# A change to a kernel

A Trainium2 kernel in raw Bass. Each change is traced through the code before it is run; then its result is given, and at the end why.

## The inputs

From the reference program:

~~~python
D_MODEL = 2048
BATCH = 1
SEQ = 256
DEPTH = 1
CHUNK = 64
D_CONV = 1024
CONV_WIDTH = 31
N_HEADS = 16
HEAD_DIM = 64
D_ATTN = N_HEADS * HEAD_DIM
IDX_HEADS = 16
IDX_DIM = 64
TOPK_MAX = 256
Q_BLOCK = 128
N_BRANCH = 2
D_FF = -(-8 * D_MODEL // (3 * 256)) * 256
EPS = 1e-6
SZ_GLU = 2 * D_CONV
SZ_IQ = IDX_HEADS * IDX_DIM
SZ_GATE = N_BRANCH * D_MODEL
OFF_1 = SZ_GLU
OFF_2 = OFF_1 + D_ATTN
OFF_3 = OFF_2 + D_ATTN
OFF_4 = OFF_3 + D_ATTN
OFF_5 = OFF_4 + SZ_IQ
OFF_6 = OFF_5 + IDX_DIM
OFF_7 = OFF_6 + IDX_HEADS
D_IN = OFF_7 + SZ_GATE
MIX_WIDTH = D_MODEL
ATTN_WIDTH = MIX_WIDTH // 2
CONV_WIDTH_2 = MIX_WIDTH - ATTN_WIDTH
N_HEADS_2 = 8
HEAD_DIM_2 = ATTN_WIDTH // N_HEADS_2
QK_DIM = HEAD_DIM_2 // 2
CONV_K = 3
D_FF_2 = ((8 * D_MODEL + 3 * 256 - 1) // (3 * 256)) * 256
N_BUCKETS = 32
MAX_DISTANCE = 128
NORM_EPS = 1e-6
SUBLN_EPS = 1e-5
IN_COLS = 3 * ATTN_WIDTH + 3 * CONV_WIDTH_2
_drawn_inputs = setup_inputs
def setup_inputs(seed=0):
    out = dict(first_inputs(seed))
    for name, value in second_inputs(seed + 1).items():
        if name != "x":
            out[name + "_2"] = value
    return out
def setup_inputs(seed=0):
    import zlib
    import numpy as np
    out = dict(_drawn_inputs(seed))
    spreads = {}
    factors = {'b_conv_ln': 5.285,
     'g_post_ffn': 2.715,
     'lambda_q2_2': 8.0,
     'lambda_k2_2': 8.0,
     'lambda_q1_2': 8.0,
     'lambda_k1_2': 8.0,
     'subln_gain_2': 2.93}
    for name, (base, spread) in spreads.items():
        noise = np.random.default_rng([zlib.crc32(name.encode()), seed]).standard_normal(out[name].shape)
        drawn = base * np.exp(spread * noise) if base else spread * noise
        out[name] = __import__('jax').numpy.asarray(drawn.astype(out[name].dtype))
    for name, factor in factors.items():
        out[name] = (out[name] * factor).astype(out[name].dtype)
    return out
~~~

## The kernel

This version passes the check below. Parts that the changes do not touch are left out, as marked.

~~~python
from collections import namedtuple
import numpy as np
import concourse.bass as bass
from concourse import mybir
T = 256
D = 2048
KW = 31
FCUT = [(0, 24), (24, 20)]
NRAW = 4
NSPL = 3
AHEAD = 2
ACTK = 24
# ... lines 13 to 33 left out
        self.kind, self.j, self.x, self.st = kind, j, x, st
        self.first, self.last, self.apart, self.by = first, last, apart, by
        self.p0 = self.p1 = None
        self.emptied = []
        self.before = None
class Plan:
    def __init__(self):
        self.units, self.pieces, self.chunks = [], [], []
        self.ada_at, self.mark = {}, {}
        self.later, self.owed, self.turn = [], 0.0, 0
        self.ada_no = {}
        self.count = {"ACT": 0, "DVE": 0}
        self.last_of = {}
    def ada(self, queue, n):
        for tag in [queue.pop(0) for _ in range(min(n, len(queue)))]:
            self.ada_no[tag] = len(self.ada_no) + 1
            self.ada_at.setdefault(len(self.pieces), []).append(len(self.units))
            self.units.append(Unit("ada", "w_ada", (tag[0] * 16 + tag[1]) * 128 * 2048, 4, 512, tag, self.ada_no[tag]))
    def chunk(self, kind, j, x, by, st=None, first=True, last=True, apart=False, evictions=2):
# ... lines 53 to 55 left out
        ch = Chunk(kind, j, x, st, first, last, apart, by)
        ch.before = self.last_of.get(st) if first else None
# ... lines 58 to 64 left out
    def mm(self, ch, src, off, kt, n, k0, share=0.0):
        for half in range(2):
            h = kt // 2
            ch.p1 = len(self.pieces)
            ch.p0 = ch.p1 if ch.p0 is None else ch.p0
            self.pieces.append(Piece(len(self.units), half, h, n, ch, range(k0 + half * h, k0 + half * h + h)))
        self.units.append(Unit("mm", src, off, kt, n, None, None))
        self.owed += share
        if self.owed >= 1:
            self.owed -= 1
            self.ada(self.later, 1)
    def three(self, chs, src, blocks):
        order = [(ch, half) for half in range(2) for ch in chs]
        for i, c in enumerate(blocks):
            for half in range(2):
# ... lines 80 to 82 left out
                self.pieces.append(Piece(len(self.units), half, 2, 512, ch, range(2 * h, 2 * h + 2)))
            self.units.append(Unit("mm", src, c * 4 * 128 * 2048, 4, 512, None, None))
            yield i
# ... lines 86 to 91 stand in the diff
    p = Plan()
    early = [(w, c) for c in range(16) for w in (1, 0)]
    p.later += [(2, c) for c in range(16)]
# ... lines 95 to 128 left out
    for j in range(4):
        p.cols(p.chunk("wo", j, "mix", "DVE", apart=j == 3), "w_o", j, range(4), 4, 0.9)
    assert not p.later
    p.later += [(5, c) for c in range(16)]
# ... lines 133 to 140 stand in the diff
        p.cols(p.chunk("v2", j, "g0", "ACT"), "w_in_2", 4 + j, range(4), 4)
    p.here("conv2")
    for j in range(2):
        p.cols(p.chunk("gatec2", j, "g0", "ACT"), "w_in_2", 8 + j, range(4), 4)
# ... lines 145 to 147 left out
    for c in (0, 2):
        two = []
# ... lines 150 to 156 left out
    p.here("end")
    return p
def plan_ffn(p, layer, ext):
# ... lines 160 to 165 stand in the diff
            p.cols(ch, "w_up" + ext, f0 // 4 + c, range(4), 4, 0.25)
        p.here(f"down{layer}{part}")
        for j in range(4):
# ... lines 169 to 177 left out
    def one(self, *step):
        self.n += 1
        assert self(*step)[1] == self.n, (step, self.n)
        return self.sem, 1
class Waits:
    def __init__(self, engine):
        self.engine, self.passed = engine, {}
    def wait_ge(self, sem, value):
        if self.passed.get(sem.name, 0) < value:
            self.passed[sem.name] = value
            self.engine.wait_ge(sem, value)
class Lane:
    def __init__(self):
        self.jobs, self.n = [], 0
    def begin(self, slot, job):
        self.n += 1
        self.jobs.append([slot, self.n, job])
    def slot(self, s):
        for job in sorted(j for j in self.jobs if j[0] <= s):
            try:
                while job[0] <= s:
                    job[0] = s + next(job[2])
            except StopIteration:
                self.jobs.remove(job)
def build(nc, A):
# ... lines 203 to 212 left out
    P = make_plan()
    M = P.mark
    NP = len(P.pieces)
    def sb(name, shape, dt=f32):
        return nc.alloc_sbuf_tensor(name, [128] + shape, dt)
    X = sb("X", [2, D])
# ... lines 219 to 221 left out
    HTh = sb("HTh", [16, T], f32r)
    HTl = sb("HTl", [16, T], f32r)
    GT = sb("GT", [D])
    ident = sb("ident", [128])
# ... lines 226 to 230 left out
    MA = sb("MA", [2, 16])
    MB = sb("MB", [2, 16])
# ... lines 233 to 268 left out
    stg = [at(f"stg{i}", 75776 + 2048 * i, [512]) for i in range(6)]
# ... lines 270 to 281 left out
    RR = SUMS[:, 56:60]
    GROW = at("GROW", 75776 + 2048 * 6, [128])
    assert P0 + 75776 + 2048 * 6 + 512 <= nc.sbuf_usable_end
    bank = [nc.alloc_psum_tensor(f"bank{i}", [128, 512], f32) for i in range(6)]
    both = nc.alloc_psum_tensor("bank67", [128, 2, 512], f32)
    bank += [both[:, 0, :], both[:, 1, :]]
    spare = [0]
    def cols(n):
        spare[0] += n
        assert spare[0] <= 256
        return STT[:, spare[0] - n:spare[0]]
# ... lines 293 to 295 left out
    rr_res = [cols(2) for _ in range(4)]
    rr_mod = cols(2)
    xx, xm_sum, mm_sum, lin = [cols(2) for _ in range(4)]
    xm, mm = cols(8), cols(8)
    junk = PR0[:, :, :].rearrange("p a b -> p (a b)")
    def vec(name, i=0, n=1):
        a, m = vl[name]
        return VECS[:, a + i:a + i + n]
    def r32(ap):
        return ap.bitcast(f32)
    def tri(ap, a):
        return ap.rearrange("p (a b) -> p a b", a=a)
    def cs(j):
        return slice(j * 512, j * 512 + 512)
    def tk(t):
        return slice(t * 128, t * 128 + 128)
    def pair(ap, c):
        return ap[:, c:c + 2, :].rearrange("p a b -> p (a b)")
    S = nc.alloc_semaphore
    raw_in = [S(f"raw{i}_in") for i in range(NRAW)]
    vec_in, lam_in, c_in, row_in, grow_out, rb_in, rd_out, scr_in, bt_in, out_done = [
        S(n) for n in ("vec_in", "lam_in", "c_in", "row_in", "grow_out", "rb_in", "rd_out", "scr_in", "bt_in", "out_done")]
    x_in = [S(f"x{i}_in") for i in range(2)]
    hi_done, lo_done, pe_done, pe_t0 = [S(n) for n in ("hi_done", "lo_done", "pe_done", "pe_t0")]
    emptied = {"ACT": S("act_emptied"), "DVE": S("dve_emptied")}
    ada_done = S("ada_done")
    def steps(name, items):
        return Steps(nc, name, items)
    R = range
# ... lines 325 to 327 left out
    ada_mod = steps("ada_mod", [(4, j) for j in R(4)])
    gr_dve = steps("gr_dve", list(R(2)))
    gr_pe = steps("gr_pe", list(R(2)))
    gr_act = steps("gr_act", list(R(2)))
# ... lines 332 to 356 left out
    ON_ACT = [j % 4 != 3 for j in R(KW)]
# ... lines 358 to 366 left out
    mt_dve = steps("mt_dve", [(j, t) for j in R(4) for t in R(2)])
    sq_act = [steps(f"sq{n}_act", [(j, t) for j in R(4) for t in R(2)]) for n in R(4)]
    late = [(3, 0), (3, 1)]
    times = [steps(f"times{n}_dve", [(j, t) for j in R(3) for t in R(2)] + late) for n in R(4)]
# ... lines 371 to 378 stand in the diff
                                             "mmean0", "msum1", "mmean1", "minv0", "minv1"]))
    res_dve.append(steps("res3_dve", ["sum0", "mean0", "inv0", (0, 0), (1, 0), "sum1", "mean1", (2, 0), "inv1", *TQ[3:]]))
    res_act = [
        steps("res0_act", ["root0", "mroot0", "root1", "mroot1"]),
        steps("res1_act", ["root0", "root1", *QT, "mroot0", "mroot1"]),
        steps("res2_act", ["root0", "root1", *QT, "mroot0", "mroot1"]),
        steps("res3_act", ["root0", "root1"])]
# ... lines 386 to 395 stand in the diff
    f_dve = [steps(f"f{n}_dve", f_items) for n in R(2)]
    TJ2 = [(n, j, t) for n in ("q", "k") for j in R(2) for t in R(2)]
    TJ2 += [("u", 0, 0), ("u", 0, 1), ("g", 0, 0), ("g", 0, 1), ("u", 1, 0), ("u", 1, 1), ("g", 1, 0), ("g", 1, 1)]
    t2_pe = steps("t2_pe", TJ2)
    t2_act = steps("t2_act", [x for x in TJ2 if x[0] != "g"])
    gated = steps("gated_dve", [x for x in TJ2 if x[0] == "g"])
# ... lines 402 to 404 left out
    dif_dve = [steps(f"dif{t}_dve", [(k, g) for g in R(4) for k in
                                     ("l0", "l1", "l2", "l3", "max", "rec", "lm0", "a0", "w0", "lm1", "a1", "w1")]
                     + ["mean", "inv", "norm", "ev0", "lo0", "ev1", "lo1"]) for t in R(2)]
    c2_dve = steps("c2_dve", ["pad", *[(j, c) for c0 in (0, 4) for j in R(3) for c in R(c0, c0 + 4)], "mean", "inv",
# ... lines 409 to 411 left out
    ends = {ch.p1: ch for ch in P.chunks if ch.last}
    aparts = [ch for ch in P.chunks if ch.apart]
    final = {"wo": 0, "out2c": 2}
    last_of = dict(zip((ch.p1 for ch in aparts), range(4)))
    def chunk_of(kind, j):
        return next(ch for ch in P.chunks if ch.kind == kind and ch.j == j and ch.last)
    def empty(kind, j, t):
        ch = chunk_of(kind, j)
# ... lines 420 to 424 left out
    def ada_of(which, c):
        return ada_done, P.ada_no[(which, c)]
    def flat(i):
        return raw[i % NRAW][:, :, :].rearrange("p a b -> p (a b)")
    def piece_aps(p):
        pc = P.pieces[p]
        n = pc.kt * pc.n
        return flat(pc.unit)[:, pc.half * n:pc.half * n + n], whi[p % NSPL][:, 0:n], wlo[p % NSPL][:, 0:n]
# ... lines 433 to 439 stand in the diff
            w.wait_ge(*att_act[0]("hi", k // 2))
            w.wait_ge(*att_act[1]("hi", k // 2))
        elif x == "ct":
# ... lines 443 to 448 stand in the diff
            w.wait_ge(*part_act[1](k))
        elif x == "f1":
            w.wait_ge(*part_act[2](k))
        elif x == "at2":
            w.wait_ge(*dif_act[0](f"hi{k // 4}"))
            w.wait_ge(*dif_act[1](f"hi{k // 4}"))
        elif x == "ct2":
# ... lines 456 to 462 stand in the diff
            w.wait_ge(*att_dve[0]("lo", k // 2))
            w.wait_ge(*att_dve[1]("lo", k // 2))
        elif x == "ct":
# ... lines 466 to 471 stand in the diff
            w.wait_ge(*g_dve[1](k))
        elif x == "f1":
            w.wait_ge(*g_dve[2](k))
        elif x == "at2":
            w.wait_ge(*dif_dve[0](f"lo{k // 4}"))
            w.wait_ge(*dif_dve[1](f"lo{k // 4}"))
        elif x == "ct2":
            w.wait_ge(*c2_dve("lo", k // 2 * 2))
# ... lines 480 to 497 left out
    SUM0 = 163
    def conv_slot(n):
# ... lines 500 to 505 stand in the diff
    def part_before(n, q):
        return 4 * (q - 2) + 3
# ... lines 508 to 550 left out
    def tensor(e):
        w = Waits(e)
        lane = Lane()
        def transposes(dst, src, n):
            for r in R(n):
# ... lines 556 to 561 stand in the diff
            xh, xl = XS[ch.x]
            w.wait_ge(hi_done, s + 1)
            if s == ch.p0 and ch.before:
                w.wait_ge(emptied[ch.before.by], ch.before.emptied[-1])
            if ch.kind == "kiwi":
                o = bank[2 * ch.st][0:80, 0:T]
                for ps in R(3):
                    if ps == 2:
# ... lines 570 to 578 stand in the diff
                return
            if ch.apart and s == ch.p1 - 1:
                half(s, 0)
                return
            if ch.apart and s == ch.p1:
                half(s, 0).then_inc(pe_t0, 1)
                half(s - 1, 1).then_inc(pe_done, 1)
                half(s, 1).then_inc(pe_done, 1)
# ... lines 587 to 602 stand in the diff
                             (lo if ps == 2 else hi)[:, j * 512:j * 512 + 512],
# ... lines 604 to 609 stand in the diff
            for j in R(4):
                e.matmul(bank[j][:, :], ones[0:1, :], CROW[0:1, cs(j)], start=True, stop=True).then_inc(*pro_pe.one(j))
        def xt(c):
            if c >= 4:
                w.wait_ge(*xt_act(c - 4))
            for j in R(4):
                cc, t = c + j // 2, j % 2
                w.wait_ge(x_in[t], 16)
                w.wait_ge(*pro_act(f"dg{t}"))
# ... lines 619 to 672 left out
        def attend(t):
            nk = 128 * (t + 1)
            bs = [bank[7]] if t == 0 else [bank[6], bank[5]]
# ... lines 676 to 724 left out
        def mix_t(j, t):
            b = bank[6 + t]
            w.wait_ge(*mix_dve("add", j, t))
            if j:
                w.wait_ge(*mt_dve(j - 1, t))
            else:
                w.wait_ge(*cv_dve("inv"))
# ... lines 732 to 785 stand in the diff
                w.wait_ge(*(gated(*TJ2[i - 1]) if TJ2[i - 1][0] == "g" else t2_act(*TJ2[i - 1])))
            else:
                w.wait_ge(*g_dve[1](11))
                w.wait_ge(*part_act[1](11))
# ... lines 790 to 869 left out
        lane.begin(SUM0, conv_sums())
        for j in R(4):
# ... lines 872 to 887 stand in the diff
        def copy(dst, src, scale=1.0):
            return e.activation(dst, src, ACT.Copy, scale=scale)
        def split(p):
            src, hi, lo = piece_aps(p)
            arrived(w, P.pieces[p].unit)
            if p >= NSPL:
                w.wait_ge(pe_done, p - NSPL + 1)
            copy(hi, src).then_inc(hi_done, 1)
        def square(junk, src, out):
            return e.activation(junk, src, ACT.Square, accum_out=out)
        def evict(ch, ts=R(2)):
            for t in ts:
# ... lines 900 to 946 left out
                elif ch.kind == "gate":
# ... lines 948 to 952 left out
                    e.activation(SG[:, t, :], B[:, :], ACT.Silu,
                                 scale=RR[:, 2 + t:3 + t] if n else 1.0).then_inc(emptied["ACT"], 1)
# ... lines 955 to 1136 left out
        def root(n, ap, after, name):
            w.wait_ge(*after)
            e.activation(ap, ap, ACT.Sqrt).then_inc(*res_act[n].one(name))
# ... lines 1140 to 1149 left out
        def row_squares(j, t):
            w.wait_ge(*rows_of(0, j, t))
            if (j, t) == (0, 0):
                w.wait_ge(*cv_dve("norm", 1))
            else:
                w.wait_ge(*mm_act(*JT[JT.index((j, t)) - 1]))
            e.activation(junk[:, 0:512], FO[:, t, cs(j)], ACT.Square, scale=D ** -0.5,
                         accum_out=mm[:, 4 * t + j:4 * t + j + 1]).then_inc(*mm_act.one(j, t))
# ... lines 1158 to 1168 left out
            xt_copy(14)
            yield 1
        def sqrt_table():
# ... lines 1172 to 1216 stand in the diff
            w.wait_ge(*f_turn[n](part, c, 15))
            if c == 0:
                w.wait_ge(pe_done, M[f"ffn{n}{part}"])
            copy(ACTh[:, 4 * c:4 * c + 4, :], FT[:, :, :]).then_inc(*f_act[n].one(part, c))
            yield 1
        def t2_job(i):
            name, j, t = TJ2[i]
            w.wait_ge(*t2_pe(name, j, t))
            dst, skip = {"q": (qT, 0), "k": (kT, 0), "u": (u2T, 2)}[name]
            copy(dst[:, 4 * j:4 * j + 4, skip + t * 128:skip + t * 128 + 128], tri(bank[4][:, :], 4)).then_inc(
                *t2_act.one(name, j, t))
            yield 1
# ... lines 1229 to 1290 left out
        e.activation(rr1, ss1, ACT.Sqrt, bias=eps1, scale=1.0 / D).then_inc(*pro_act.one("root"))
# ... lines 1292 to 1321 left out
        for n in R(2):
            lane.begin(GT_SLOT[n] + 1, gate_row(n))
        for j in R(3):
# ... lines 1325 to 1360 stand in the diff
        M_, A_, S_ = ALU.mult, ALU.add, ALU.subtract
        def stt(dst, a, s, b, op0, op1):
            return e.scalar_tensor_tensor(dst, a, s, b, op0, op1)
        def low(p):
            src, hi, lo = piece_aps(p)
            w.wait_ge(hi_done, p + 1)
            e.tensor_tensor(lo, src, r32(hi), S_).then_inc(lo_done, 1)
        def ada(i):
            which, c = P.units[i].tag
            layer = which // 3
            out = (MB, MA, GTC)[which % 3][:, layer, c:c + 1]
            src = flat(i)
            arrived(w, i)
            w.wait_ge(*pro_act("csil", 3))
            w.wait_ge(vec_in, 16)
            e.tensor_tensor_reduce(src, src, CB[:, :], 1.0, vec("bada", which * 16 + c), M_, A_, out).then_inc(ada_done, 1)
# ... lines 1377 to 1403 left out
                e.tensor_tensor(HTl[:, c, :], xT[:, c, :], r32(HTh[:, c, :]), S_).then_inc(*fh_dve.one("lo", c))
# ... lines 1405 to 1415 left out
                e.tensor_tensor(dst, src, GPB[:, cs(j)], M_).then_inc(emptied["DVE"], 1)
            else:
                e.tensor_tensor(src, src, GPB[:, cs(j)], M_).then_inc(*times[n].one(j, t))
        def late(n, t):
            if n in (0, 2):
                times_row(n, 3, t, bank[2 * chunk_of("wo" if n == 0 else "out2c", 3).st + t][:, :])
            else:
                times_row(n, 3, t, FO[:, t, cs(3)])
        def evict(ch, ts=R(2)):
# ... lines 1425 to 1431 left out
                    e.tensor_tensor(VV[:, t, 0:512] if (j, n) == (3, 6) else pt, B, pt, A_).then_inc(emptied["DVE"], 1)
# ... lines 1433 to 1461 left out
                    e.tensor_tensor(FO[:, t, cs(j)], B, FO[:, t, cs(j)], A_).then_inc(emptied["DVE"], 1)
# ... lines 1463 to 1581 left out
            e.tensor_scalar(stg[5][:, 0:T], bank[7][:, 0:T], 1.0 / 1024, EPS, M_, A_).then_inc(*cv_dve.one("mean"))
# ... lines 1583 to 1592 left out
                e.tensor_tensor(CTl[:, c, :], cv[:, c, :], r32(CTh[:, c, :]), S_).then_inc(*cv_dve.one("lo", c))
# ... lines 1594 to 1606 left out
        def add(n, q, t):
            src = (FO, FO, FO2, FO)[n]
            w.wait_ge(*res_dve[n](f"inv{t}"))
            w.wait_ge(*rows_of(n, q, t))
            if n == 0:
                w.wait_ge(x_in[t], 32)
            else:
                w.wait_ge(*res_dve[n - 1](q, t))
            stt(X[:, t, cs(q)], src[:, t, cs(q)], rr_res[n][:, t:t + 1], X[:, t, cs(q)], M_, A_).then_inc(
                *res_dve[n].one(q, t))
        def mean(n, out, k, t, after, name):
            w.wait_ge(*after)
            e.tensor_reduce(out, SUMS[:, 8 * k + 4 * t:8 * k + 4 * t + 4], AX.X, A_).then_inc(
                *res_dve[n].one(f"{name}sum{t}"))
            w.wait_ge(*res_dve[n](f"{name}sum{t}"))
            e.tensor_scalar(out, out, 1.0 / D, EPS, M_, A_).then_inc(*res_dve[n].one(f"{name}mean{t}"))
        def inverse(n, out, t, name):
            w.wait_ge(*res_act[n](f"{name}root{t}"))
            e.reciprocal(out, out).then_inc(*res_dve[n].one(f"{name}inv{t}"))
        def cross(j, t):
            w.wait_ge(*rows_of(0, j, t))
            w.wait_ge(x_in[t], 32)
            if (j, t) != (0, 0):
                w.wait_ge(*xm_dve(*JT[JT.index((j, t)) - 1]))
            e.tensor_tensor_reduce(junk[:, 512:1024], X[:, t, cs(j)], FO[:, t, cs(j)], 2.0 / D, 0.0, M_, A_,
                                   xm[:, 4 * t + j:4 * t + j + 1]).then_inc(*xm_dve.one(j, t))
        def cross_job(j):
            if j == 0:
                e.tensor_scalar(xx, ss1, 1.0 / D, EPS, M_, A_).then_inc(*xx_dve.one("mean"))
# ... lines 1636 to 1638 left out
        def square_mean(t):
            rd, c = res_dve[0], slice(t, t + 1)
            w.wait_ge(*xm_dve(3, t))
            e.tensor_reduce(xm_sum[:, c], xm[:, 4 * t:4 * t + 4], AX.X, A_).then_inc(*rd.one(f"xsum{t}"))
            w.wait_ge(*mm_act(3, t))
            e.tensor_reduce(mm_sum[:, c], mm[:, 4 * t:4 * t + 4], AX.X, A_).then_inc(*rd.one(f"msum{t}"))
            w.wait_ge(*rd(f"inv{t}"))
            w.wait_ge(*rd(f"msum{t}"))
            stt(lin[:, c], mm_sum[:, c], rr_res[0][:, c], xm_sum[:, c], M_, A_).then_inc(*rd.one(f"lin{t}"))
            w.wait_ge(*rd(f"lin{t}"))
            w.wait_ge(*xx_dve("mean"))
# ... lines 1650 to 1691 stand in the diff
                    w.wait_ge(*m_dve("full", c + 1))
                    e.tensor_tensor(pair(HTl, c), sg[:, :], r32(pair(HTh, c)), S_).then_inc(*m_dve.one("lo", c))
# ... lines 1694 to 1718 stand in the diff
                inverse(n, RR[:, 2 * n - 2 + t:2 * n - 1 + t], t, "m")
        def turned(n, part, c, ops):
            before = f_items.index((part, c)) - 1
            for t in R(2):
                w.wait_ge(*empty("up", (n, part, c), t))
            if before >= 0:
                w.wait_ge(*f_act[n](*f_items[before]))
                w.wait_ge(*f_dve[n](*f_items[before]))
# ... lines 1727 to 1775 left out
            e.tensor_scalar(sums, sums, 1.0 / 128, 1e-5, M_, A_).then_inc(*dd.one("mean"))
# ... lines 1777 to 1819 left out
        def conv2():
            w.wait_ge(*c2_pe("sum"))
            w.wait_ge(*t2_pe("u", 1, 1))
            e.tensor_scalar(stg[2][:, 0:T], bank[7][:, 0:T], 1.0 / 1024, EPS, M_, A_).then_inc(*c2_dve.one("mean"))
# ... lines 1824 to 1882 left out
        for j in R(2):
            lane.begin(M["conv2"] + 24 * j + 19, taps(4 * j))
            for t in R(2):
# ... lines 1886 to 1899 stand in the diff
                    if s == 2:
                        for _ in first_h(1):
                            pass
# ... lines 1903 to 1909 stand in the diff
    def gpsimd(e):
        w = Waits(e)
        e.memset(ident[:, :], 0.0).then_inc(*pro_pool.one("zero"))
        w.wait_ge(*pro_pool("zero"))
        e.affine_select(out=ident[:, :], in_=ident[:, :], compare_op=ALU.not_equal, fill=1.0, base=0,
                        pattern=[[-1, 128]], channel_multiplier=1).then_inc(*pro_pool.one("ident"))
# ... lines 1916 to 1938 left out
def arrays_of(inp):
    g = {k: np.asarray(v) for k, v in inp.items()}
    w_in = g["w_in"][0]
    vec = {
# ... lines 1943 to 1965 left out
    blocks = out["w_in"].reshape(-1, 128, 4, 512)
    a, b, c = [blocks[4 * i].copy() for i in FIRST[:3]]
    for i, two in zip(FIRST[:3], [(a[:, :2], b[:, :2]), (c[:, :2], a[:, 2:]), (b[:, 2:], c[:, 2:])]):
        blocks[4 * i] = np.concatenate(two, axis=1)
    out["w_kiwi"] = w_in[:, 6144:6224].reshape(16, 128, 80).transpose(1, 0, 2).reshape(-1)
    out["w_in_2"] = tiles(g["w_in_2"][0])
# ... lines 1972 to 1994 left out
~~~

## The check

Each version is built for the chip and then run in the instruction-level simulator with its race detector on. The run must end, and the outputs must be finite and agree with the reference within bounds. A version can fail by a data race, a semaphore race, a deadlock, NaN or inf, wrong values, a read of memory that it has not written, or a refusal by the build. The simulator fills memory that was never written with NaN and refuses most reads of bytes that still belong to an earlier tile.

## Change 1, to the kernel above

~~~diff
--- before.py
+++ after.py
@@ -86,6 +86,10 @@
     def cols(self, ch, src, c, kgs, nkg, share=0.0):
         for i, g in enumerate(kgs):
             self.mm(ch, src, (c * nkg + g) * 128 * 2048, 4, 512, 4 * i, share)
+    def two(self, chs, srcs, nkg):
+        for g in range(nkg):
+            for ch, (src, c) in zip(chs, srcs):
+                self.mm(ch, src, (c * nkg + g) * 128 * 2048, 4, 512, 4 * g)
     def here(self, name):
         self.mark[name] = len(self.pieces)
 def make_plan():
@@ -133,8 +137,7 @@
     plan_ffn(p, 0, "")
     assert not p.later
     p.here("in2")
-    for j in range(2):
-        p.cols(p.chunk("q2", j, "g0", "ACT"), "w_in_2", j, range(4), 4)
+    p.two([p.chunk("q2", j, "g0", "ACT") for j in range(2)], [("w_in_2", j) for j in range(2)], 4)
     for j in range(2):
         p.cols(p.chunk("k2", j, "g0", "ACT"), "w_in_2", 2 + j, range(4), 4)
     for j in range(2):
@@ -160,6 +163,11 @@
     for part, (f0, fn) in enumerate(FCUT):
         p.here(f"ffn{layer}{part}")
         for c in range(fn // 4):
+            if part == 0 and c == 0:
+                chs = [p.chunk("gate", (layer, 0, 0), f"f{layer}", "ACT"), p.chunk("up", (layer, 0, 0), f"f{layer}", "DVE")]
+                p.two(chs, [("w_gate" + ext, 0), ("w_up" + ext, 0)], 4)
+                p.owed += 1.0
+                continue
             ch = p.chunk("gate", (layer, part, c), f"f{layer}", "ACT")
             p.cols(ch, "w_gate" + ext, f0 // 4 + c, range(4), 4)
             ch = p.chunk("up", (layer, part, c), f"f{layer}", "DVE")
@@ -371,8 +379,8 @@
     QT = [(q, t) for q in R(4) for t in R(2)]
     TQ = [(q, t) for t in R(2) for q in R(4)]
     JT = QT
-    res_dve = [steps("res0_dve", ["sum0", "mean0", "inv0", "xsum0", "msum0", "lin0", "quad0", (0, 0), "minv0", "dg0",
-                                  "sum1", "mean1", "inv1", "xsum1", "msum1", "lin1", "quad1", (0, 1), "minv1", "dg1",
+    res_dve = [steps("res0_dve", ["sum0", "mean0", "inv0", "xsum0", "msum0", "lin0", "quad0", (0, 0), "minv0", "xs0",
+                                  "sum1", "mean1", "inv1", "xsum1", "msum1", "lin1", "quad1", (0, 1), "minv1", "xs1",
                                   *QT[2:]])]
     for n in (1, 2):
         res_dve.append(steps(f"res{n}_dve", ["sum0", "mean0", "inv0", (0, 0), "sum1", "mean1", "inv1", *QT[1:], "msum0",
@@ -386,10 +394,15 @@
     xx_dve = steps("xx_dve", ["mean"])
     xm_dve = steps("xm_dve", [(j, t) for j in R(4) for t in R(2)])
     mm_act = steps("mm_act", [(j, t) for j in R(4) for t in R(2)])
-    part_pe = [steps(f"part{n}_pe", list(R(0, 16, 2))) for n in R(3)]
-    part_act = [steps(f"part{n}_act", list(R(16))) for n in R(3)]
-    m_dve = steps("m_dve", [s for c in R(0, 16, 2) for s in (("full", c), ("full", c + 1), ("lo", c))])
-    g_dve = [None] + [steps(f"g{n}_dve", list(R(16))) for n in (1, 2)]
+    q0_pe = [steps(f"q0{n}_pe", list(R(2))) for n in R(3)]
+    q0_act = [steps(f"q0{n}_act", [(c, t) for t in R(2) for c in R(4)]) for n in R(3)]
+    q0_dve = [steps("q00_dve", [("hi", 0, 0), ("hi", 2, 0), ("lo", 0), ("hi", 0, 1), ("hi", 2, 1), ("lo", 1)])]
+    q0_dve += [steps(f"q0{n}_dve", [("lo", c, t) for t in R(2) for c in R(4)]) for n in (1, 2)]
+    xs_act = steps("xs_act", [(q, t) for q in R(1, 4) for t in R(2)])
+    part_pe = [steps(f"part{n}_pe", list(R(4, 16, 2))) for n in R(3)]
+    part_act = [steps(f"part{n}_act", list(R(4, 16))) for n in R(3)]
+    m_dve = steps("m_dve", [s for c in R(4, 16, 2) for s in (("full", c), ("full", c + 1), ("lo", c))])
+    g_dve = [None] + [steps(f"g{n}_dve", list(R(4, 16))) for n in (1, 2)]
     f_items = [(p, c) for p in R(2) for c in R(FCUT[p][1] // 4)]
     f_turn = [steps(f"f{n}_turn", [(p, c, i) for p, c in f_items for i in R(16)]) for n in R(2)]
     f_act = [steps(f"f{n}_act", f_items) for n in R(2)]
@@ -433,7 +446,7 @@
     XS = {"h": (HTh, HTl), "g0": (HTh, HTl), "f0": (HTh, HTl), "f1": (HTh, HTl), "mix": (HTh, HTl), "at": (ATh, ATl),
           "at2": (ATh, ATl), "ct": (CTh, CTl), "ct2": (CTh, CTl), "a00": (ACTh, ACTl), "a01": (ACTh, ACTl),
           "a10": (ACTh, ACTl), "a11": (ACTh, ACTl)}
-    def wait_hi(w, x, k):
+    def wait_hi(w, x, k, t):
         if x == "h":
             w.wait_ge(*fh_act(k))
         elif x == "at":
@@ -443,6 +456,10 @@
             w.wait_ge(*cv_act("hi", k))
         elif x == "mix":
             w.wait_ge(*mt_act(k // 4, 1))
+        elif x == "f0" and k < 4:
+            w.wait_ge(*q0_dve[0]("hi", k // 2 * 2, t))
+        elif x in ("g0", "f1") and k < 4:
+            w.wait_ge(*q0_act[1 if x == "g0" else 2](k, t))
         elif x == "f0":
             w.wait_ge(*part_act[0](k))
         elif x == "g0":
@@ -456,7 +473,7 @@
             w.wait_ge(*c2_act("hi", k // 2 * 2))
         else:
             w.wait_ge(*f_act[int(x[1])](int(x[2]), k // 4))
-    def wait_lo(w, x, k):
+    def wait_lo(w, x, k, t):
         if x == "h":
             w.wait_ge(*fh_dve("lo", k))
         elif x == "at":
@@ -466,6 +483,10 @@
             w.wait_ge(*cv_dve("lo", k))
         elif x == "mix":
             w.wait_ge(*mt_dve(k // 4, 1))
+        elif x == "f0" and k < 4:
+            w.wait_ge(*q0_dve[0]("lo", t))
+        elif x in ("g0", "f1") and k < 4:
+            w.wait_ge(*q0_dve[1 if x == "g0" else 2]("lo", k, t))
         elif x == "f0":
             w.wait_ge(*m_dve("lo", k // 2 * 2))
         elif x == "g0":
@@ -500,6 +521,9 @@
         return CONV0 + 4 * n // 3
     GT_SLOT = [M["conv"] + 6, M["down01"] - 2]
     B0, B1, B2, B3 = M["ffn00"], M["in2"], M["ffn10"], M["end"]
+    starts = {B0: 0, B1: 1, B2: 2}
+    def q0_block(c, t):
+        return bank[4 + 2 * t + c // 2][:, c % 2 * 128:c % 2 * 128 + 128]
     DIF0 = M["conv2"] - 12
     def part_banks(q):
         return bank[4 + 2 * (q % 2)], bank[5 + 2 * (q % 2)]
@@ -556,6 +580,11 @@
                 i = e.transpose(dst[:, r * 128:r * 128 + 128], src[:, r * 128:r * 128 + 128], ident[:, :])
             return i
         def piece(s):
+            if s in starts:
+                begin(starts[s])
+                return
+            if s - 1 in starts:
+                return
             pc = P.pieces[s]
             ch = pc.chunk
             hi, lo = whi[s % NSPL], wlo[s % NSPL]
@@ -570,9 +599,9 @@
                         w.wait_ge(lo_done, s + 1)
                     for j, k in enumerate(pc.ks):
                         if ps == 0:
-                            wait_hi(w, ch.x, k)
+                            wait_hi(w, ch.x, k, 1)
                         elif ps == 1:
-                            wait_lo(w, ch.x, k)
+                            wait_lo(w, ch.x, k, 1)
                         i = e.matmul(o, (lo if ps == 2 else hi)[:, j * 80:j * 80 + 80], (xl if ps == 1 else xh)[:, k, :],
                                      start=ps == 0 and k == 0, stop=ps == 2 and k == 15)
                 i.then_inc(pe_done, 1)
@@ -587,16 +616,21 @@
                 return
             half(s, 0, 1).then_inc(pe_done, 1)
         def half(s, *ts):
+            for ps in R(3):
+                i = one_pass(s, ps, *ts)
+            return i
+        def one_pass(s, ps, *ts):
             pc = P.pieces[s]
             ch = pc.chunk
             hi, lo = whi[s % NSPL], wlo[s % NSPL]
             xh, xl = XS[ch.x]
-            for ps, j, t in [(ps, j, t) for ps in R(3) for j in R(pc.kt) for t in ts]:
+            w.wait_ge(hi_done, s + 1)
+            for j, t in [(j, t) for j in R(pc.kt) for t in ts]:
                 k = pc.ks[j]
                 if ps == 0:
-                    wait_hi(w, ch.x, k)
+                    wait_hi(w, ch.x, k, t)
                 elif ps == 1:
-                    wait_lo(w, ch.x, k)
+                    wait_lo(w, ch.x, k, t)
                 else:
                     w.wait_ge(lo_done, s + 1)
                 i = e.matmul(bank[2 * ch.st + t][:, :], (xl if ps == 1 else xh)[:, k, tk(t)],
@@ -604,6 +638,47 @@
                              start=ch.first and ps == 0 and s == ch.p0 and j == 0,
                              stop=ch.last and ps == 2 and s == ch.p1 and j == pc.kt - 1)
             return i
+        def first_quarter(n, t):
+            if t == 0:
+                if n == 0:
+                    w.wait_ge(*gr_act(0))
+                    w.wait_ge(*mt_dve(3, 1))
+                elif n == 1:
+                    w.wait_ge(*gr_act(1))
+                else:
+                    w.wait_ge(*c2_dve("inv"))
+                    w.wait_ge(*gated("g", 1, 1))
+                    for u in R(2):
+                        w.wait_ge(*dif_dve[u]("ev1"))
+            w.wait_ge(*(res_dve[n](0, t) if n else res_dve[0](f"xs{t}")))
+            for c in R(4):
+                src = X[:, t, c * 128:c * 128 + 128] if n else stg[4 + t][:, c * 128:c * 128 + 128]
+                i = e.transpose(q0_block(c, t), src, ident[:, :])
+            i.then_inc(*q0_pe[n].one(t))
+        def begin(n):
+            a = (B0, B1, B2)[n]
+            b = a + 1
+            ch = P.pieces[a].chunk
+            first_quarter(n, 0)
+            w.wait_ge(emptied[ch.before.by], ch.before.emptied[-1])
+            one_pass(a, 0, 0)
+            one_pass(a, 2, 0)
+            if n:
+                one_pass(a, 1, 0)
+            one_pass(b, 0, 0)
+            first_quarter(n, 1)
+            if n == 0:
+                one_pass(a, 1, 0)
+            else:
+                one_pass(b, 1, 0)
+            one_pass(a, 0, 1)
+            one_pass(a, 2, 1)
+            one_pass(b, 0, 1)
+            if n == 0:
+                one_pass(b, 1, 0)
+            one_pass(b, 2, 0, 1)
+            one_pass(a, 1, 1).then_inc(pe_done, 1)
+            one_pass(b, 1, 1).then_inc(pe_done, 1)
         def c_row():
             w.wait_ge(*pro_dve("ones"))
             w.wait_ge(c_in, 16)
@@ -732,54 +807,29 @@
                 w.wait_ge(*att_dve[1]("lo", 3))
             transposes(b, MIX[:, t, cs(j)], 4).then_inc(*mt_pe.one(j, t))
             yield 1
-        def modulated(q):
+        def quarter(n, q):
             bs = part_banks(q)
-            if q == 0:
-                w.wait_ge(*gr_act(0))
-                w.wait_ge(*mt_dve(3, 1))
-            elif q >= 2:
-                w.wait_ge(*part_act[0](4 * (q - 2) + 3))
-                w.wait_ge(*m_dve("lo", 4 * (q - 2) + 2))
+            if q < 3:
+                w.wait_ge(*q0_act[n](3, 1))
+                if n:
+                    w.wait_ge(*q0_dve[n]("lo", 3, 1))
             else:
-                w.wait_ge(*mt_dve(3, 1))
+                w.wait_ge(*part_act[n](7))
+                w.wait_ge(*(g_dve[n](7) if n else m_dve("lo", 6)))
             for t in R(2):
-                w.wait_ge(*res_dve[0](f"dg{t}"))
-                w.wait_ge(*res_dve[0](q, t))
+                w.wait_ge(*(res_dve[n](q, t) if n else xs_act(q, t)))
                 for i, c in enumerate(R(4 * q, 4 * q + 4, 2)):
                     for j in R(2):
                         o = 256 * j + 128 * t
-                        m = e.matmul(bs[i][:, o:o + 128], X[:, t, (c + j) * 128:(c + j) * 128 + 128], stg[5][:, tk(t)],
-                                     start=True, stop=True)
-                    if t:
-                        m.then_inc(*part_pe[0].one(c))
-        def gained(n, q):
-            bs = part_banks(q)
-            if q >= 2:
-                w.wait_ge(*part_act[n](4 * (q - 2) + 3))
-                w.wait_ge(*g_dve[n](4 * (q - 2) + 3))
-            elif n == 1:
-                w.wait_ge(*gr_act(1))
-            else:
-                w.wait_ge(*c2_dve("inv"))
-                w.wait_ge(*gated("g", 1, 1))
-                for t in R(2):
-                    w.wait_ge(*dif_dve[t]("ev1"))
-            for t in R(2):
-                w.wait_ge(*res_dve[n](q, t))
-                for i, c in enumerate(R(4 * q, 4 * q + 4, 2)):
-                    for j in R(2):
-                        o = 256 * j + 128 * t
-                        m = e.transpose(bs[i][:, o:o + 128], X[:, t, (c + j) * 128:(c + j) * 128 + 128], ident[:, :])
+                        k = (c + j) * 128
+                        src = X[:, t, k:k + 128] if n else stg[4 + t][:, k - 512 * q:k - 512 * q + 128]
+                        m = e.transpose(bs[i][:, o:o + 128], src, ident[:, :])
                     if t:
                         m.then_inc(*part_pe[n].one(c))
         def norm_parts(n):
-            for q in R(4):
-                if n == 0:
-                    modulated(q)
-                    yield 2 if q else 1
-                else:
-                    gained(n, q)
-                    yield 1
+            for q in R(1, 4):
+                quarter(n, q)
+                yield (3, 4, 1)[q - 1]
         def t2_job(i):
             name, j, t = TJ2[i]
             if i:
@@ -872,16 +922,18 @@
             for t in R(2):
                 lane.begin(M["conv"] + 4 * j + 6 + t, mix_t(j, t))
         for n, b in enumerate((B0, B1, B2)):
-            lane.begin(b, norm_parts(n))
+            lane.begin(b + 3, norm_parts(n))
         for i, (name, j, t) in enumerate(TJ2):
-            lane.begin(T2_SLOT[name] + (24 if name in "ug" else 8) * j + 1 + t, t2_job(i))
+            lane.begin(t2_slot(name, j, t), t2_job(i))
         for t in R(2):
             lane.begin(DIF0 + 7 * (t == 0), differ(t))
         lane.begin(M["out2"] + 5, conv2_sum())
         for s in R(NP):
             lane.slot(s)
             piece(s)
-    T2_SLOT = {"q": B1 + 8, "k": B1 + 24, "u": M["conv2"] + 16, "g": M["conv2"] + 24}
+    T2_SLOT = {"q": B1 + 14, "k": B1 + 24, "u": M["conv2"] + 16, "g": M["conv2"] + 24}
+    def t2_slot(name, j, t):
+        return T2_SLOT[name] + {"q": 2, "k": 8, "u": 24, "g": 24}[name] * j + 1 + t
     def scalar(e):
         w = Waits(e)
         lane = Lane()
@@ -1172,45 +1224,90 @@
             w.wait_ge(*pro_dve("ones"))
             e.activation(LC[:, 7:8], ones[:, 0:1], ACT.Sqrt)
             yield 1
-        def residual(n, t):
-            evict(aparts[n], (t,))
-            if n == 0 and t:
+        def full(t, *blocks):
+            for c in blocks:
+                w.wait_ge(*ada_mod(4, 3))
+                w.wait_ge(*ada_of(3, 15))
+                w.wait_ge(*sq_act[0](1, t))
+                w.wait_ge(*q0_pe[0](t))
+                e.activation(stg[2 + t][:, c * 128:c * 128 + 128], q0_block(c, t), ACT.Identity,
+                             bias=MB[:, 1, c:c + 1], scale=MA[:, 1, c:c + 1]).then_inc(*q0_act[0].one(c, t))
+        def gain_hi(n, t, *blocks):
+            for c in blocks:
+                w.wait_ge(*q0_pe[n](t))
+                w.wait_ge(pe_done, B1 if n == 1 else M["out2"])
+                e.activation(HTh[:, c, tk(t)], q0_block(c, t), ACT.Identity,
+                             scale=vec("g3" if n == 1 else "g4", c)).then_inc(*q0_act[n].one(c, t))
+        def res_root(n, t):
+            root(n, rr_res[n][:, t:t + 1], res_dve[n](f"mean{t}"), f"root{t}")
+        def boundary(n, s):
+            evict(aparts[n], (0,))
+            res_root(n, 0)
+            if n == 0:
+                row_squares(3, 0)
+            split(s + AHEAD)
+            if n == 0:
+                evict(aparts[0], (1,))
                 root(0, rr_mod[:, 0:1], res_dve[0]("quad0"), "mroot0")
-            root(n, rr_res[n][:, t:t + 1], res_dve[n](f"mean{t}"), f"root{t}")
-            if n == 0:
-                row_squares(3, t)
-                if t:
-                    root(0, rr_mod[:, 1:2], res_dve[0]("quad1"), "mroot1")
+                res_root(0, 1)
+                full(0, 0, 1)
+                row_squares(3, 1)
+                full(0, 2, 3)
+                root(0, rr_mod[:, 1:2], res_dve[0]("quad1"), "mroot1")
+                full(1, 0, 1, 2, 3)
+                return
+            if n == 1:
+                gain_hi(1, 0, 0, 1)
+                evict(aparts[1], (1,))
+            else:
+                evict(aparts[2], (1,))
+                gain_hi(2, 0, 0, 1)
+            gain_hi(n, 0, 2)
+            res_root(n, 1)
+            gain_hi(n, 0, 3)
+            gain_hi(n, 1, 0, 1, 2, 3)
+        def scaled(q):
+            for t in R(2):
+                w.wait_ge(*res_dve[0](q, t))
+                w.wait_ge(*res_dve[0](f"xs{t}"))
+                if q > 1:
+                    w.wait_ge(*part_pe[0](4 * q - 2))
+                else:
+                    w.wait_ge(*q0_pe[0](t))
+                e.activation(stg[4 + t][:, :], X[:, t, cs(q)], ACT.Identity, scale=rr_mod[:, t:t + 1]).then_inc(
+                    *xs_act.one(q, t))
         def modulated(q):
             bs = part_banks(q)
             for i, c in enumerate(R(4 * q, 4 * q + 4, 2)):
                 w.wait_ge(*part_pe[0](c))
                 for j in R(2):
-                    w.wait_ge(pe_done, M["ffn00"])
+                    w.wait_ge(pe_done, B0)
                     e.activation(HTh[:, c + j, :], bs[i][:, j * T:j * T + T], ACT.Identity, bias=MB[:, 1, c + j:c + j + 1],
                                  scale=MA[:, 1, c + j:c + j + 1]).then_inc(*part_act[0].one(c + j))
+        def residual(n, t):
+            evict(aparts[n], (t,))
+            res_root(n, t)
         def norm_modulated():
-            w.wait_ge(*ada_mod(4, 3))
-            w.wait_ge(*ada_of(3, 15))
-            for q in R(4):
+            for q in R(1, 4):
+                scaled(q)
+                yield 1
                 modulated(q)
-                yield 2 if q else 1
+                yield (2, 3, 1)[q - 1]
         def norm_gained(n):
             gain = "g3" if n == 1 else "g4"
             for q in R(4):
                 bs = part_banks(q)
-                for i, c in enumerate(R(4 * q, 4 * q + 4, 2)):
+                for i, c in enumerate(R(4 * q, 4 * q + 4, 2) if q else ()):
                     w.wait_ge(*part_pe[n](c))
-                    w.wait_ge(pe_done, (B0, B1, B2)[n] if n == 1 else M["out2"])
+                    w.wait_ge(pe_done, B1 if n == 1 else M["out2"])
                     for j in R(2):
                         e.activation(HTh[:, c + j, :], bs[i][:, j * T:j * T + T], ACT.Identity,
                                      scale=vec(gain, c + j)).then_inc(*part_act[n].one(c + j))
-                yield 1
-            for q in R(4):
+                if q:
+                    yield 1
                 for t in R(2):
                     res_square(n, q, t)
-                if q % 2:
-                    yield 1
+                yield (2, 2, 3, 1)[q]
             for t in R(2):
                 root(n, RR[:, 2 * n - 2 + t:2 * n - 1 + t], res_dve[n](f"mmean{t}"), f"mroot{t}")
         def turned(n, part, c):
@@ -1325,36 +1422,35 @@
             lane.begin(M["wo"] + 8 * j + 13, rows_job(j))
         for b in (B0, B1, B2, B3):
             lane.begin(b - 6, sqrt_table())
-        lane.begin(B0, norm_modulated())
-        lane.begin(B1, norm_gained(1))
-        lane.begin(B2, norm_gained(2))
+        lane.begin(B0 + 2, norm_modulated())
+        lane.begin(B1 + 1, norm_gained(1))
+        lane.begin(B2 + 1, norm_gained(2))
         for n in R(2):
             for part, c in f_items:
                 at_slot, ops = turn_slot(n, part, c)
                 lane.begin(at_slot + 16 // ops, turned(n, part, c))
         for i, (name, j, t) in enumerate(TJ2):
             if name != "g":
-                lane.begin(T2_SLOT[name] + (24 if name == "u" else 8) * j + 1 + t, t2_job(i))
+                lane.begin(t2_slot(name, j, t), t2_job(i))
         for t in R(2):
             lane.begin(DIF0 + 7 * (t == 0), differ(t))
         lane.begin(M["out2"] + 3, conv2_act())
         lane.begin(M["out2"] + 8, row_load("norm_mix_post_2", res_dve[1](3, 1), dif_pe[0]("OT1"), dif_pe[1]("OT1")))
         lane.begin(M["down10"], row_load("norm_ffn_post_2", res_dve[2](3, 1)))
         for s in R(NP + 1):
-            if s in last_of:
-                for t in R(2):
-                    residual(last_of[s], t)
-            if s - 1 in last_of:
-                lane.slot(s)
             if s == 2:
                 for _ in first_h(1):
                     pass
-            if s + AHEAD < NP:
+            if s + 1 in starts:
+                boundary(starts[s + 1], s)
+            elif s in last_of:
+                for t in R(2):
+                    residual(last_of[s], t)
+            elif s + AHEAD < NP:
                 split(s + AHEAD)
             if s - 1 in ends and s - 1 not in last_of:
                 evict(ends[s - 1])
-            if s - 1 not in last_of:
-                lane.slot(s)
+            lane.slot(s)
     def vector(e):
         w = Waits(e)
         lane = Lane()
@@ -1650,42 +1746,102 @@
             stt(rr_mod[:, c], lin[:, c], rr_res[0][:, c], xx[:, c], M_, A_).then_inc(*rd.one(f"quad{t}"))
         def residual(n, t):
             rr = rr_res[n][:, t:t + 1]
-            if n % 2:
-                evict(aparts[n], (t,))
-            if (n, t) == (3, 1):
+            evict(aparts[n], (t,))
+            if t:
                 add(3, 1, 0)
             mean(n, rr, n, t, sq_act[n](3, t), "")
-            if t == 0 or n == 0:
+            if t == 0:
                 late(n, t)
-            if (n, t) == (3, 1):
+            else:
                 add(3, 2, 0)
-            if n == 0:
-                cross(3, t)
             inverse(n, rr, t, "")
-            if n == 0:
-                square_mean(t)
-            if (n, t) == (3, 1):
+            if t:
                 late(3, 1)
                 add(3, 3, 0)
             add(n, 0, t)
-            if n == 0:
-                diagonal(t)
-        def diagonal(t):
+        def scaled(t):
             inverse(0, rr_mod[:, t:t + 1], t, "m")
             w.wait_ge(*res_dve[0](f"minv{t}"))
+            w.wait_ge(*res_dve[0](0, t))
+            w.wait_ge(*sq_act[0](2, t))
             w.wait_ge(*cv_act("hi", 7))
-            e.tensor_scalar(stg[5][:, tk(t)], ident[:, :], rr_mod[:, t:t + 1], None, M_).then_inc(
-                *res_dve[0].one(f"dg{t}"))
+            e.tensor_scalar(stg[4 + t][:, :], X[:, t, cs(0)], rr_mod[:, t:t + 1], None, M_).then_inc(
+                *res_dve[0].one(f"xs{t}"))
+        def high(t, *blocks):
+            src = tri(stg[2 + t][:, :], 4)
+            for c in blocks:
+                w.wait_ge(*q0_act[0](c + 1, t))
+                w.wait_ge(pe_done, B0)
+                e.tensor_copy(HTh[:, c:c + 2, tk(t)], src[:, c:c + 2, :]).then_inc(*q0_dve[0].one("hi", c, t))
+        def rest(n, t, *blocks):
+            if n == 0:
+                w.wait_ge(*q0_dve[0]("hi", 2, t))
+                e.tensor_tensor(HTl[:, 0:4, tk(t)], tri(stg[2 + t][:, :], 4), r32(HTh[:, 0:4, tk(t)]), S_).then_inc(
+                    *q0_dve[0].one("lo", t))
+            for c in blocks:
+                w.wait_ge(*q0_act[n](c // 2 * 2 + 1, t))
+                stt(HTl[:, c, tk(t)], q0_block(c, t), vec("g3" if n == 1 else "g4", c),
+                    r32(HTh[:, c, tk(t)]), M_, S_).then_inc(*q0_dve[n].one("lo", c, t))
+        def boundary(n, s):
+            rr = rr_res[n]
+            if n == 1:
+                evict(aparts[1], (0,))
+            mean(n, rr[:, 0:1], n, 0, sq_act[n](3, 0), "")
+            late(n, 0)
+            if n == 0:
+                cross(3, 0)
+            inverse(n, rr[:, 0:1], 0, "")
+            if n == 0:
+                square_mean(0)
+            add(n, 0, 0)
+            if n == 0:
+                scaled(0)
+            if n == 1:
+                evict(aparts[1], (1,))
+                rest(1, 0, 0, 1)
+            mean(n, rr[:, 1:2], n, 1, sq_act[n](3, 1), "")
+            if n == 0:
+                late(0, 1)
+                cross(3, 1)
+                high(0, 0)
+            if n == 2:
+                rest(2, 0, 0, 1)
+            inverse(n, rr[:, 1:2], 1, "")
+            if n == 0:
+                square_mean(1)
+                high(0, 2)
+            add(n, 0, 1)
+            if n == 0:
+                scaled(1)
+                rest(0, 0)
+                high(1, 0, 2)
+            else:
+                rest(n, 0, 2, 3)
+            pieces_ahead(s)
+            if n == 0:
+                rest(0, 1)
+            else:
+                rest(n, 1, 0, 1, 2, 3)
+        def pieces_ahead(s):
+            if s >= 0:
+                for i in P.ada_at.get(s + AHEAD, ()):
+                    ada(i)
+            low(s + AHEAD)
         def norm_modulated():
-            for q in R(4):
+            for t in R(2):
+                add(0, 1, t)
+            yield 3
+            for q in R(1, 4):
                 bs = part_banks(q)
                 for i, c in enumerate(R(4 * q, 4 * q + 4, 2)):
                     sg = stg[c // 2 % 4]
                     w.wait_ge(*part_act[0](c + 1))
-                    if c >= 8:
+                    if c >= 12:
                         w.wait_ge(*m_dve("lo", c - 8))
+                    elif c >= 8:
+                        w.wait_ge(*sq_act[0](3, 1))
                     else:
-                        w.wait_ge(*sq_act[0](3, 1))
+                        w.wait_ge(*q0_dve[0]("lo", c // 2 % 2))
                     for j in R(2):
                         e.tensor_scalar(sg[:, j * T:j * T + T], bs[i][:, j * T:j * T + T], MA[:, 1, c + j:c + j + 1],
                                         MB[:, 1, c + j:c + j + 1], M_, A_).then_inc(*m_dve.one("full", c + j))
@@ -1694,25 +1850,27 @@
                 if q < 3:
                     for t in R(2):
                         add(0, q + 1, t)
-                yield 2 if q else 1
+                yield (3, 4, 1)[q - 1]
         def norm_gained(n):
             gain = "g3" if n == 1 else "g4"
+            if n == 2:
+                late(2, 1)
             for t in R(2):
                 add(n, 1, t)
-            for q in R(4):
-                if 1 <= q < 3:
-                    for t in R(2):
-                        if q + 1 == 3 and t == 1:
-                            late(n, 1)
-                        add(n, q + 1, t)
+            yield 3
+            for q in R(1, 4):
                 bs = part_banks(q)
                 for i, c in enumerate(R(4 * q, 4 * q + 4, 2)):
                     w.wait_ge(*part_act[n](c + 1))
                     for j in R(2):
                         stt(HTl[:, c + j, :], bs[i][:, j * T:j * T + T], vec(gain, c + j), r32(HTh[:, c + j, :]), M_,
                             S_).then_inc(*g_dve[n].one(c + j))
-                yield 1
-            yield 2
+                if q < 3:
+                    if n == 1 and q == 2:
+                        late(1, 1)
+                    for t in R(2):
+                        add(n, q + 1, t)
+                yield (3, 4, 2)[q - 1]
             for t in R(2):
                 mean(n, RR[:, 2 * n - 2 + t:2 * n - 1 + t], 4 + n, t, res_act[n](3, t), "m")
             for t in R(2):
@@ -1886,14 +2044,14 @@
                 lane.begin(T2_SLOT["g"] + 24 * j + 1 + t, gate_t(j, t))
         lane.begin(M["out2"] + 5, conv2())
         for s in R(-AHEAD, NP + 1):
-            if s in last_of:
+            if s - 1 in ends and ends[s - 1].kind == "part":
+                evict(ends[s - 1])
+            if s + 1 in starts:
+                boundary(starts[s + 1], s)
+            elif s in last_of:
                 for t in R(2):
                     residual(last_of[s], t)
-            if s - 1 in last_of:
-                lane.slot(s)
-            if s - 1 in ends and ends[s - 1].kind == "part":
-                evict(ends[s - 1])
-            if s + AHEAD < NP:
+            elif s + AHEAD < NP:
                 if s >= 0:
                     for i in P.ada_at.get(s + AHEAD, ()):
                         ada(i)
@@ -1903,7 +2061,7 @@
                 low(s + AHEAD)
             if s - 1 in ends and s - 1 not in last_of and ends[s - 1].kind != "part":
                 evict(ends[s - 1])
-            if s >= 0 and s - 1 not in last_of:
+            if s >= 0:
                 lane.slot(s)
         for q in R(1, 4):
             add(3, q, 1)
~~~

### Trace

1. Hunks in order.
- `Plan.two`: interleaves the units of two chunks; used for `q2` and the first gate/up pair.
- `res0_dve`: `dg{t}` becomes `xs{t}`. New semaphores `q0_pe`, `q0_act`, `q0_dve`, `xs_act`; `part_*`, `m_dve`, `g_dve` start at block 4.
- `wait_hi`/`wait_lo` take `t`; blocks k<4 wait on `q0_*`.
- `starts`, `q0_block`: banks 4 to 7.
- PE: `one_pass`, `first_quarter`, `begin`, `quarter`; lanes move to `b + 3`; `t2_slot`.
- ACT: `full`, `gain_hi`, `boundary`, `scaled`; `stg[2..5]`, `HTh`; new main loop.
- DVE: `residual` cut down, `scaled`, `high`, `rest`, `boundary`; `HTh`, `HTl`, `stg`; new main loop.

2. Plan. With `two`, pieces B..B+15 alternate by unit: B, B+1 first chunk k 0..3; B+2, B+3 second chunk k 0..3; B+4.. k 4..7; B+8.. k 8..11; B+12.. k 12..15. `owed += 1.0` replaces four shares of 0.25; each later `mm` pops one ada while `owed >= 1`, so the 16 are still emptied: 11 up chunks give 11 per layer, and the remainder comes from omitted lines with unchanged shares. How `chunk` picks `st` is left out.

3. Main loops. The apart chunk ends at p1 = B-1 (wo j=3 directly before `ffn00`), so s = B-1 is both in `last_of` and `s + 1 in starts`; `boundary` runs. ACT's `boundary` does `split(B+1)`, DVE's `pieces_ahead` does `low(B+1)`. For n=3, s = NP-1 and `s + AHEAD < NP` is false, so the `elif` drops no split. The evictions at s = B stay skipped by `s - 1 not in last_of`.

4. Split slot. `split(B+1)` waits `pe_done >= B-1`, meaning pieces up to B-2. PE raises this after `half(s - 1, 1)`, after `pe_t0`, with no dependence on boundary work. `split(B+2)` at s = B needs `pe_done >= B`; `split(B+3)` needs B+1, raised at the end of `begin`, which needs only `hi_done`/`lo_done` B+2 and `q0_*`. All come from s = B-1. Matmuls complete in program order (the Trainium skill, PSUM — Partial Sum Buffer), so the increments on the last two passes cover all of a and b.

5. `begin`, start flags. Bank t=0 first gets `one_pass(a, 0, 0)`, bank t=1 first gets `one_pass(a, 0, 1)`; both carry `start`. All twelve (piece, ps, t) passes occur once for n=0 and for n>0. Is the t=1 bank free? `emptied[...] >= ch.before.emptied[-1]` is waited before both. The second chunk starts at B+2 through `piece`, whose `ch.before` wait covers the apart chunk if it shares its banks.

6. Deadlock walk, n=0. PE `first_quarter(0,0)` needs `xs0`. DVE reaches it through `sq_act[0](3,0)`, `root0`, `mm_act(3,0)`, `mroot0`. ACT issues evict t0, root0, `row_squares(3,0)`, split, evict t1 (needs only PE), mroot0 after `quad0`. `quad0` precedes `inverse "m"`. Then ACT `root1` needs `mean1`, which DVE issues after `scaled(0)`. `full(0,0,1)` needs `q0_pe(0)`; DVE `high(0,0)` follows `late(0,1)`, `cross(3,1)`; ACT `row_squares(3,1)` needs `late(0,1)`. `square_mean(1)` needs `mm_act(3,1)`; `high(0,2)` needs `full(0,2,3)`, issued before `mroot1`. PE `one_pass(a,2,0)` needs `lo_done >= B+1`, low(B), issued at s = B-2. `one_pass(b,0,0)` needs split(B+1) and hi 2; then `first_quarter(0,1)` needs `xs1`; `high(1,..)` follows. On PE, `low(B+1)` is needed only at `one_pass(b, 2, 0, 1)`. No cycle. Step orders match: `res0_dve` sequence sum0…quad0,(0,0),minv0,xs0,sum1,mean1,inv1,…; `res0_act` root0, mroot0, root1, mroot1; `q0_dve[0]` hi00, hi20, lo0, hi01, hi21, lo1.

7. n=1. DVE: evict t0, mean0, late, inv0, add(0,0), evict t1, `rest(1,0,0,1)` waits `q0_act(1,0)`, issued by ACT before evict t1. `gain_hi(1,0,2)`, `res_root(1,1)` needs `mean1`, after `rest`. PE `one_pass(a,1,0)` needs lo 0,1; `first_quarter(1,1)` needs (0,1); `one_pass(b,1,0)` needs `rest(n,0,2,3)`, which needs `gain_hi(n,0,3)` after root1. No cycle; n=2 follows the same shape.

8. PSUM banks of `q0_block`: t=0 uses bank 4 (c 0,1) and 5 (c 2,3); t=1 uses 6 and 7. Two engines on one bank at once collide even for reads. DVE `rest` on c waits `q0_act(c // 2 * 2 + 1, t)`, so ACT has finished both blocks of that bank. For n=1, DVE reads bank 4 while ACT reads bank 5 only. `first_quarter(n,1)` writes banks 6,7 after the t=0 waits on the same queue.

9. `quarter`. q=1 uses banks 6,7, q=2 banks 4,5: both wait `q0_act(3,1)` and, for n>0, `lo 3,1`, the last readers. For n=0 DVE reads no q0 bank. q=3 reuses 6,7 after `part_act(7)` and `g_dve(7)`/`m_dve("lo",6)`, the last readers of q=1.

10. `stg[4+t]`, n=0. ACT `scaled(1)` overwrites after `q0_pe[0](t)`; `scaled(2)` waits `part_pe(6)`, `scaled(3)` waits `part_pe(10)`. These two `part_pe` increments each sit on the last t=1 transpose of their quarter, and `q0_pe[0](t)` on the last transpose for its t, so all reads are done. Lane slots: ACT scaled(1) B+2, modulated B+3, scaled(2) B+5, modulated B+6, scaled(3) B+9, modulated B+10; PE quarters B+3, B+6, B+10; DVE adds B, q1 B+3, q2 B+6, q3 B+10. PE needs k4 at B+4, k8 at B+8, k12 at B+12. At ACT slot B+3, `split(B+5)` needs `pe_done >= B+3`, piece B+2, before PE's slot B+3. DVE add q2 at B+3 precedes scaled(2) at B+5. Consistent.

11. `stg[2+t]`. `full` writes after `sq_act[0](1,t)`; `high` and `rest` read after `q0_act`. DVE `norm_modulated` c=4 uses `stg[2]` and waits lo 0; c=6 uses `stg[3]` and waits lo 1 (`6 // 2 % 2` = 1). c=8,10 use `stg[0]`,`stg[1]` after `sq_act(3,1)`; c=12,14 wait lo 4, lo 6. DVE `scaled` waits `sq_act[0](2,t)` for `stg[4+t]`. These waits fit a rotation of (j,t) over six `stg`; the eviction lines are left out, so the earlier readers of `stg[2..5]` are not shown. DVE `scaled` is ordered behind `add(0,0,t)`, `rows_of` and `cross(3,t)`-fed `minv`, which follow the DVE readers.

12. `HTh`/`HTl` overwrite. `high` waits `pe_done >= B0`; `rest(0)` follows `hi 2`. `gain_hi` waits B1 or `M["out2"]` as the old code did; `rest` follows it. `high` is a DVE `tensor_copy` into f32r, where ACT wrote before; DVE already writes f32r `HTl`, and rounding in a copy is an output cast. The Trainium skill does not say whether the copy rounds; if not, lo is zero and precision depends on PE truncation. This stays open.

13. `late`. n=1: `late(1,1)` precedes `add(1,3,t)` at q=2. n=2: `late(2,1)` reads the out2c bank at slot B2, and piece B2+2 waits `emptied` for it; DVE gets there without PE beyond `begin`. `evict "part"` moved ahead of `boundary` at most raises its increment earlier than boundary work.

14. `res_square` on ACT: q0 at B+1; q1 parts B+3, squares B+4; q2 B+6, B+7; q3 B+9, B+10; roots B+13. DVE q3 B+10, means B+12. `res_dve` order (1,0),(1,1),(2,*),(3,*),msum holds. ACT's q3 job at slot B+9 waits `part_pe(12)`, which PE issues at B+10, before piece B+10. PE needs pieces up to B+9 split: ACT has split B+11 by then (needs `pe_done >= B+9`). Pieces B+8, B+9 need `g_dve(8..11)` (DVE B+6) and lows; `add(n,3,t)` is at B+6; `g_dve(7)` at B+3. PE reaches slot B+10 unaided, so the early wait only stalls.

15. `t2_slot` q: B1+15, +16, +17, +18. q2 j=0 ends at B1+13, evicted at ACT s = B1+14; j=1 ends B1+15, evicted B1+16, used from B1+17. Bank 4 reuse at i=0 waits `g_dve[1](11)`, `part_act[1](11)`, the last readers of banks 4,5. The gate eviction for n>0 reads `RR` at B+14, after roots at B+13 and DVE inverses at B+12 waiting on them; DVE has issued low(B+14) before that wait, and ACT's split(B+15) needs only piece B+12.

16. Weighing. No printed line shows a cycle, an unordered access or a step-order mismatch. The riskiest new access is DVE's PSUM read in `rest` beside ACT's `gain_hi`, closed by `w.wait_ge(*q0_act[n](c // 2 * 2 + 1, t))`. Residual risk lies in the omitted `stg` users and the f32r copy. The forecast is a pass.

Verdict before the run: it passes the check (chance of passing: 66 in 100).

### Result

The version passed the check. It also gave the right result on a Trainium2 chip.

## Why change 1 passed

A near version failed with a data race:

~~~text
PsumBankConflict: PSUM bank conflict (core 0): DVE READ(bank4) and the earlier Activation READ(bank4) both use PSUM bank 4, partitions 0-31, and nothing orders them: the earlier instruction is Activation instruction #980 and engine DVE is only synchronized with Activation instructions through #977.
Prior Instruction I-3589 : ACT Activation out=[dt.float32r@HTh_set+512:[[4096, 128], [1, 128]]] in=[dt.float32@bank4_set+256:[[512, 128], [1, 128]], 0, dt.float32@VECS_set+34:[[497, 128], [1, 1]], 0] func=ActivationFunctionType.Identity  update:S[q01_act]++1
[cut]
~~~

From that version to this one (the hunks that bear on the fault; 2 others are left out):

~~~diff
--- before.py
+++ after.py
@@ -523,4 +523,6 @@
     B0, B1, B2, B3 = M["ffn00"], M["in2"], M["ffn10"], M["end"]
     starts = {B0: 0, B1: 1, B2: 2}
+    def q0_block(c, t):
+        return bank[4 + 2 * t + c // 2][:, c % 2 * 128:c % 2 * 128 + 128]
     DIF0 = M["conv2"] - 12
     def part_banks(q):
@@ -650,6 +652,8 @@
                         w.wait_ge(*dif_dve[u]("ev1"))
             w.wait_ge(*(res_dve[n](0, t) if n else res_dve[0](f"xs{t}")))
-            src = X[:, t, cs(0)] if n else stg[4 + t]
-            transposes(bank[4 + t], src, 4).then_inc(*q0_pe[n].one(t))
+            for c in R(4):
+                src = X[:, t, c * 128:c * 128 + 128] if n else stg[4 + t][:, c * 128:c * 128 + 128]
+                i = e.transpose(q0_block(c, t), src, ident[:, :])
+            i.then_inc(*q0_pe[n].one(t))
         def begin(n):
             a = (B0, B1, B2)[n]
@@ -1233,5 +1237,5 @@
                 w.wait_ge(*q0_pe[n](t))
                 w.wait_ge(pe_done, B1 if n == 1 else M["out2"])
-                e.activation(HTh[:, c, tk(t)], bank[4 + t][:, c * 128:c * 128 + 128], ACT.Identity,
+                e.activation(HTh[:, c, tk(t)], q0_block(c, t), ACT.Identity,
                              scale=vec("g3" if n == 1 else "g4", c)).then_inc(*q0_act[n].one(c, t))
         def res_root(n, t):
@@ -1776,6 +1780,6 @@
                     *q0_dve[0].one("lo", t))
             for c in blocks:
-                w.wait_ge(*q0_act[n](c, t))
-                stt(HTl[:, c, tk(t)], bank[4 + t][:, c * 128:c * 128 + 128], vec("g3" if n == 1 else "g4", c),
+                w.wait_ge(*q0_act[n](c // 2 * 2 + 1, t))
+                stt(HTl[:, c, tk(t)], q0_block(c, t), vec("g3" if n == 1 else "g4", c),
                     r32(HTh[:, c, tk(t)]), M_, S_).then_inc(*q0_dve[n].one("lo", c, t))
         def boundary(n, s):
~~~

The tightest place is the first quarter for n = 1 and 2, where ACT's `gain_hi` and DVE's `rest` read the same transposed blocks from PSUM. The deciding rule is in the Trainium skill, PSUM — Partial Sum Buffer: two engines on one bank and quadrant at once collide, reads against reads and disjoint columns included. The message enforces the same rule.

In the near version all four blocks of a row half lay in `bank[4 + t]`, and `rest` waited only on `q0_act[n](c, t)`. The message names ACT's read `bank4_set+256` into `HTh_set+512` on `q01_act`: column 2 × 128 and row 2 × 256, so `gain_hi(n, 0, 2)` with n = 1. The DVE instruction is not named. It is likely in `rest(1, 0, 0, 1)`, whose waits reach only blocks 0 and 1.

Two lines close this together. `q0_block` puts blocks 0, 1 in `bank[4 + 2 * t]` and blocks 2, 3 in the next bank. `w.wait_ge(*q0_act[n](c // 2 * 2 + 1, t))` holds DVE until ACT has finished both blocks of the bank that DVE reads. ACT's remaining `gain_hi` reads then fall in other banks. Either line alone would still leave an unordered pair in bank 4 (not run).

The trace in hindsight. Step 8 decided it, with the right bank map and wait.

False:
- Step 4, "needs only `hi_done`/`lo_done` B+2 and `q0_*`": `begin` also waits on `res_dve`, `emptied` and, for n = 0, `gr_act` and `mt_dve`, for n = 1, `gr_act`, for n = 2, `c2_dve`, `gated` and `dif_dve`.
- Step 14, "q3 B+9, B+10; roots B+13": the yield after q = 2 is 3, giving B+10, B+11 and roots at B+12. The "early wait" at B+9 does not exist.
- Step 15, "roots at B+13": B+12.

The DVE slots in steps 10, 14 and 15 assumed an unprinted start at B. Steps 2, 6, 11 and 13 rested partly on left-out lines. The simulator pass settles the `stg` ordering for the checker; the chip's right result settles the f32r copy for these inputs.

To carry over. When a change lets ACT and DVE both read slices of one PSUM region, map each slice to its bank and check that the second engine's wait covers the first engine's last access to that whole bank, not just to the same columns.
